# A change to a kernel

A Trainium2 kernel in Tile. Each change is traced through the code before it is run; then its result is given, and at the end why.

## The inputs

From the reference program:

~~~python
D_MODEL = 1024
BATCH = 1
SEQ = 512
DEPTH = 2
N_BRANCH = 4
BRANCH_WIDTH = 256
HEAD_DIM = 64
N_HEADS = BRANCH_WIDTH // HEAD_DIM
MLA_Q_RANK = 256
MLA_KV_RANK = 128
MLA_NOPE_DIM = 64
MLA_ROPE_DIM = 32
MLA_V_DIM = BRANCH_WIDTH // N_HEADS
ROPE_BASE = 10000.0
CONV_CH = BRANCH_WIDTH
CONV_WIDTH = 31
FORGET_BIAS_INIT = 3.0
Q_BLOCK = 128
N_GROUPS = 4
EXPERTS_PER_GROUP = 8
N_EXPERTS = N_GROUPS * EXPERTS_PER_GROUP
TOP_K = 2
EXPERT_FF = 256
ROW_BLOCK = 128
NORM_EPS = 1e-5
IN_SPLITS = (MLA_Q_RANK, MLA_KV_RANK, MLA_ROPE_DIM, 3 * BRANCH_WIDTH, 2 * CONV_CH, 3 * BRANCH_WIDTH, N_HEADS, N_BRANCH * D_MODEL)
N_IN = sum(IN_SPLITS)
kernel_name = 'hybrid_mla_stickbreak_conformer_fox_hiermoe'
~~~

The reference program's inputs, by name, type and shape:

~~~text
x: float32 [1, 512, 1024]
positions: int32 [1, 512]
w_in: float32 [2, 1024, 6564]
b_gate: float32 [2, 4096]
b_forget: float32 [2, 4]
mla_q_norm: float32 [2, 256]
mla_kv_norm: float32 [2, 128]
mla_w_uq: float32 [2, 256, 384]
mla_w_ukv: float32 [2, 128, 512]
conv_w: float32 [2, 31, 256]
conv_b: float32 [2, 256]
conv_ln_g: float32 [2, 256]
conv_ln_b: float32 [2, 256]
w_branch: float32 [2, 4, 256, 1024]
w_o: float32 [2, 1024, 1024]
ln1_g: float32 [2, 1024]
ln1_b: float32 [2, 1024]
w_router_group: float32 [2, 1024, 4]
b_router_group: float32 [2, 4]
w_router_expert: float32 [2, 1024, 32]
b_router_expert: float32 [2, 32]
w_exp_gate: float32 [2, 32, 1024, 256]
w_exp_up: float32 [2, 32, 1024, 256]
w_exp_down: float32 [2, 32, 256, 1024]
ln2_g: float32 [2, 1024]
ln2_b: float32 [2, 1024]
~~~

## The kernel

This version passes the check below. Parts that the changes do not touch are left out, as marked.

~~~python
from contextlib import ExitStack
import numpy as np
import concourse.bass as bass
import concourse.tile as tile
from concourse import mybir
from concourse._compat import with_exitstack
F32 = mybir.dt.float32
F32R = mybir.dt.float32r
BF = mybir.dt.bfloat16
I32 = mybir.dt.int32
AF = mybir.ActivationFunctionType
OP = mybir.AluOpType
AX = mybir.AxisListType
ENG = mybir.EngineType
PSUM = bass.MemoryType.PSUM
DRAM = bass.MemoryType.DRAM
L = 2
S = 512
D = 1024
KD = D // 128
ALPHA = float((2.0 * L) ** 0.25)
EPS = 1e-5
NEG = -1e30
NE = 32
SLOTS = 1024
CAP = 128
BOUND = "offsets follow from counts of the router's choices, which add up to the number of slots"
C_ID, C_SUF, C_STRICT, C_STEP, C_CAUS, C_DIAG, C_PRE, C_MISC = 0, 128, 256, 384, 896, 1024, 1152, 1280
C_REV, C_IO = C_MISC + 64, C_MISC + 96
NC_COLS = C_IO + 128
P_GB, P_CW, P_CB, P_CG, P_CBETA, P_QN, P_KN, P_FB, P_L1G, P_L1B = 0, 32, 94, 96, 98, 100, 102, 103, 104, 112
NP_COLS = 120
GC = 1280
TWO_PI_HI = 6.28125
TWO_PI_MID = float(np.float32(2 * np.pi - 6.28125) // np.float32(2.0 ** -20) * 2.0 ** -20)
TWO_PI_LO = float(2 * np.pi - 6.28125 - TWO_PI_MID)
MAGIC = float(1.5 * 2 ** 23)
class Op:
    def __init__(self, f=None, h=None, l=None):
        self.f, self.h, self.l = f, h, l
    def __getitem__(self, ix):
        g = lambda a: None if a is None else a[ix]
        return Op(g(self.f), g(self.h), g(self.l))
def consts_array():
# ... lines 45 to 67 left out
    c[:, C_IO:C_IO + 128] = i
    return c
@with_exitstack
def mixer_moe_kernel(ctx: ExitStack, tc: tile.TileContext, a, out, dbg=None):
    nc = tc.nc
    PE, ACT, DVE, POOL, SP = nc.tensor, nc.scalar, nc.vector, nc.gpsimd, nc.sync
    consts = ctx.enter_context(tc.tile_pool(name="consts", bufs=1))
    small = ctx.enter_context(tc.tile_pool(name="small", bufs=2))
    ps = ctx.enter_context(tc.tile_pool(name="ps", bufs=2, space=PSUM))
    dram = ctx.enter_context(tc.tile_pool(name="dram", bufs=1, space=DRAM))
    MR, HLB, UB = 3, 4, 23
    ER, HG, HD = 7, 5, 3
    ROWS = 48
    def pool(name, side="left"):
        p = tc.tile_pool(name=name, bufs=1, side=side, reuse_waits="tile")
        return p, p.__enter__()
    def close(p):
        p.__exit__(None, None, None)
    def mm(o, x, y, start, stop):
        if x.h is not None and y.h is not None:
            PE.matmul(o, x.h, y.h, start=start, stop=False)
            PE.matmul(o, x.h, y.l, start=False, stop=False)
            PE.matmul(o, x.l, y.h, start=False, stop=stop)
        else:
            PE.matmul(o, x.f, y.f, start=start, stop=stop)
    def group(o, pairs):
        for i, (x, y) in enumerate(pairs):
            mm(o, x, y, i == 0, i == len(pairs) - 1)
    def split(h, l, src, scale=1.0):
        ACT.activation(h, src, AF.Copy, scale=scale)
        if scale == 1.0:
            DVE.tensor_tensor(l, src, h, op=OP.subtract)
        else:
            DVE.scalar_tensor_tensor(l, src, scale, h, op0=OP.mult, op1=OP.subtract)
    def pbank(tag, bufs):
        return ps.tile([128, 512], F32, name="ps_" + tag, tag=tag, bufs=bufs)
    def ps_mm():
        return pbank("mm", 3)
    def ps_s():
        return pbank("s", 2)
    def ps_t():
        return pbank("t", 1)
    def ps_p():
        return pbank("p", 1)
    def ps_y():
        return pbank("y", 1)
    class Stream:
        def __init__(self, pl, tag, bufs, width):
            self.pl, self.tag, self.bufs, self.width = pl, tag, bufs, width
            self.todo, self.have = [], []
        def add(self, src):
            self.todo.append(src)
        def fill(self):
            while self.todo and len(self.have) < self.bufs - 1:
                src = self.todo.pop(0)
                n = src.shape[-1]
                r = self.pl.tile([128, self.width], F32, name=self.tag, tag=self.tag, bufs=self.bufs)
                SP.dma_start(r[:, :n], src)
                self.have.append(r[:, :n])
        def get(self):
            self.fill()
            r = self.have.pop(0)
            self.fill()
            return r
    def split_chunk(pl, src, width, bufs):
        n = src.shape[-1]
        h = pl.tile([128, width], F32R, name="wh", tag="wh", bufs=bufs)
        l = pl.tile([128, width], F32R, name="wl", tag="wl", bufs=bufs)
        split(h[:, :n], l[:, :n], src)
        return h[:, :n], l[:, :n]
    def split_group(pl, raw, c):
        nk = raw.shape[-1] // c // 2
        hs = []
        for q in range(2):
            h, l = split_chunk(pl, raw[:, q * nk * c:(q + 1) * nk * c], GC, HLB)
            hs.append((h.rearrange("p (k c) -> p k c", c=c), l.rearrange("p (k c) -> p k c", c=c)))
        return lambda k, c0, c1: Op(h=hs[k // nk][0][:, k % nk, c0:c1], l=hs[k // nk][1][:, k % nk, c0:c1])
    def weave(main, *fillers):
        done = [0] * len(fillers)
        for i, f in enumerate(main):
            f()
            for q, fl in enumerate(fillers):
                upto = (i + 1) * len(fl) // len(main)
                while done[q] < upto:
                    fl[done[q]]()
                    done[q] += 1
    cst = consts.tile([128, NC_COLS], F32, name="cst")
    SP.dma_start(cst, a["consts"])
    ident = cst[:, C_ID:C_ID + 128]
    neg_suf = cst[:, C_SUF:C_SUF + 128]
# ... lines 158 to 160 left out
    bfc = consts.tile([128, 4, 128], BF, name="bfc")
# ... lines 162 to 164 left out
    ones_b = consts.tile([128, 128], BF, name="ones_b")
    DVE.memset(ones_b, 1.0)
    ones_n = consts.tile([128, 128], F32, name="ones_n")
    DVE.memset(ones_n, -1.0)
    ones_256 = consts.tile([128, 128], F32, name="ones_256")
    DVE.memset(ones_256, 1.0 / 256)
    ones_128 = consts.tile([128, 128], F32, name="ones_128")
    DVE.memset(ones_128, 1.0 / 128)
    x_dram = dram.tile([S, D], F32, name="x_dram")
    x1_dram = dram.tile([S, D], F32, name="x1_dram")
    ys_dram = dram.tile([SLOTS + CAP, D], F32, name="ys_dram")
    cos_t = consts.tile([128, S], F32, name="cos_t")
    sin_t = consts.tile([128, S], F32, name="sin_t")
    def mixer(l, wpool_, wts, raws, xpool, xh, xl, par):
        X = Op(h=xh, l=xl)
        mpool, mp = pool("macc", "right")
        macc = mp.tile([128, KD, S], F32, name="macc")
        ypool, yp = pool("ypool", "right")
        att, ap = pool("att", "right")
        for src in (a["w_sbv"][l], a["wz"][l, 0], a["wz"][l, 1], a["wz"][l, 2], a["wz"][l, 3], a["wz"][l, 4],
                    a["w_ckv"][l], a["w_uqkv"][l]):
            raws.add(src)
        for dp in range(4):
            raws.add(a["wg"][l, 1, dp])
        for src in (a["wz"][l, 5], a["wz"][l, 6], a["w_foxv"][l]):
            raws.add(src)
        for n in (0, 2, 3):
            for dp in range(4):
                raws.add(a["wg"][l, n, dp])
        for q in range(4):
            raws.add(a["w_o"][l, q])
        def tmp(name="u", n=S):
            return ap.tile([128, n], F32, name=name, tag="u" if n == S else name, bufs=UB if n == S else 2)
        def v_put(v, t, p):
            if t % 2 == 0:
                v.append(tmp("v"))
            ACT.activation(v[t // 2][:, t % 2 * 256:t % 2 * 256 + 256], p[:, :256], AF.Copy)
        def v_get(v, t, h):
            return v[t // 2][:, t % 2 * 256 + h * 64:t % 2 * 256 + h * 64 + 64]
        def zgroup(evac, c=256, widths=(128, 128)):
            w = []
            def load():
                w.append(split_group(wts, raws.get(), c))
            def col(i):
                def f():
                    p = ps_mm()
                    c0 = sum(widths[:i])
                    group(p[:widths[i]], [(w[0](k, c0, c0 + widths[i]), X[:, k]) for k in range(KD)])
                    evac(i, p)
                return f
            return [load] + [col(i) for i in range(len(widths))]
        def vgroup(v):
            w = []
            def load():
                w.append(split_group(wts, raws.get(), 256))
            def tok(t):
                def f():
                    p = ps_mm()
                    group(p[:, :256], [(X[:, k, t * 128:(t + 1) * 128], w[0](k, 0, 256)) for k in range(KD)])
                    v_put(v, t, p)
                return f
            return [load] + [tok(t) for t in range(4)]
        def ahead(*groups):
            steps = []
            for i, g in enumerate(groups):
                if i == 0:
                    steps.append(g[0])
                if i + 1 < len(groups):
                    steps.append(groups[i + 1][0])
                steps += g[1:]
            return steps
        def run(steps):
            for f in steps:
                f()
        ys = {}
        def y_tiles(n):
            ys[n] = Op(h=yp.tile([128, 2, S], F32R, name="yh", tag="yh", bufs=3),
                       l=yp.tile([128, 2, S], F32R, name="yl", tag="yl", bufs=3))
        def y_out(n, pr, p):
            if n not in ys:
                y_tiles(n)
            split(ys[n].h[:, pr], ys[n].l[:, pr], p)
        def pv(py, hh, kt, v, h, t, first, last):
            PE.matmul(py[hh * 64:hh * 64 + 64, kt * 128:], v_get(v, kt, h), t, start=first, stop=last,
                      skip_group_check=True)
        def gate_branch(n, first):
            def unit(dp):
                w = []
                def load():
                    w.append(split_group(wts, raws.get(), 256))
                def col(c):
                    def f():
# ... lines 257 to 260 left out
                        sg = tmp("sg")
                        ACT.activation(sg, p, AF.Tanh, scale=0.5, bias=par[:, P_GB + 4 * d + n:P_GB + 4 * d + n + 1])
                        p2 = ps_p()
                        group(p2, [(w[0](KD + q, cs.start, cs.stop), ys[n][:, q]) for q in range(2)])
                        if first:
                            DVE.scalar_tensor_tensor(macc[:, d], sg, 1.0, p2, op0=OP.add, op1=OP.mult)
                        else:
                            DVE.scalar_tensor_tensor(sg, sg, 1.0, p2, op0=OP.add, op1=OP.mult)
                            POOL.tensor_tensor(macc[:, d], macc[:, d], sg, op=OP.add)
                    return f
                return [load, col(0), col(1)]
            return ahead(*[unit(dp) for dp in range(4)])
        def sb_steps(q, k, v):
# ... lines 274 to 277 left out
            def stage_a(i):
# ... lines 279 to 285 left out
                ACT.activation(e[:, :n], pz[:, :n], AF.Abs)
                ACT.activation(e[:, :n], e[:, :n], AF.Exp, scale=-1.0)
                ACT.activation(e[:, :n], e[:, :n], AF.Ln, bias=1.0)
                DVE.scalar_tensor_tensor(e[:, :n], pz[:, :n], 0.0, e[:, :n], op0=OP.max, op1=OP.add)
# ... lines 290 to 307 left out
            def stage_c(i):
                h, kt = items[i]
                if h % 2 == 0 and kt == 3:
                    py[h // 2] = ps_y()
                pv(py[h // 2], h % 2, kt, v, h, st.pop(i)[:, :S - kt * 128], kt == 3, kt == 0)
                if h % 2 and kt == 0:
                    y_out(1, h // 2, py[h // 2])
            def step(i):
                def f():
                    if i < 16:
                        stage_a(i)
                    if 1 <= i < 17:
                        stage_b(i - 1)
                    if i >= 2:
                        stage_c(i - 2)
                return f
            return [step(i) for i in range(18)]
        def softmax_steps(n, qh, kh, rows, scale, v):
            pq = {}
            py = {}
            def score(h, qt):
# ... lines 329 to 332 left out
                mx = small.tile([128, 4], F32, name="mx", bufs=6)
                DVE.tensor_reduce(mx[:, 0:1], p[:, :m], axis=AX.X, op=OP.max)
                DVE.tensor_scalar(mx[:, 1:2], mx[:, 0:1], -scale, None, op0=OP.mult)
                e = tmp("p")
                ACT.activation(e[:, :m], p[:, :m], AF.Exp, scale=scale, bias=mx[:, 1:2], accum_out=mx[:, 2:3])
                DVE.reciprocal(mx[:, 3:4], mx[:, 2:3])
                DVE.tensor_scalar(e[:, :m], e[:, :m], mx[:, 3:4], None, op0=OP.mult)
                pq[h, qt] = e
            tt = {}
            def trans(h, kt):
                m = S - kt * 128
                p = ps_t()
                for qt in range(kt, 4):
                    PE.transpose(p[:, (qt - kt) * 128:(qt - kt + 1) * 128], pq[h, qt][:, kt * 128:(kt + 1) * 128], ident)
                t = tmp("pt")
                if kt % 2:
                    DVE.tensor_copy(t[:, :m], p[:, :m])
                else:
                    ACT.activation(t[:, :m], p[:, :m], AF.Copy)
                tt[h, kt] = t[:, :m]
            def out_(h, kt):
                if h % 2 == 0 and kt == 0:
                    py[h // 2] = ps_y()
                pv(py[h // 2], h % 2, kt, v, h, tt.pop((h, kt)), kt == 0, kt == 3)
                if h % 2 and kt == 3:
                    y_out(n, h // 2, py[h // 2])
            def step(i):
                def f():
                    if i < 16:
                        score(i // 4, i % 4)
                    if 4 <= i < 20:
                        trans((i - 4) // 4, i % 4)
                    if i >= 5:
                        out_((i - 5) // 4, (i - 5) % 4)
                return f
            return [step(i) for i in range(21)]
        def rstd(p):
            v = tmp("var")
            DVE.tensor_scalar(v, p, EPS, None, op0=OP.add)
            rs = tmp("rs")
            ACT.activation(rs, v, AF.Sqrt)
            DVE.reciprocal(rs, rs)
            t = tmp("nt")
            DVE.tensor_tensor(t, rs, rs, op=OP.mult)
            DVE.tensor_tensor(t, t, v, op=OP.mult)
            DVE.tensor_scalar(t, t, -0.5, 1.5, op0=OP.mult, op1=OP.add)
            DVE.tensor_tensor(rs, rs, t, op=OP.mult)
            return rs
        def rms(z, ones):
            p = ps_mm()
            for c, (t, g) in enumerate(z):
                sq = tmp("sq")
                ACT.activation(sq, t, AF.Square)
                PE.matmul(p, ones, sq, start=c == 0, stop=c == len(z) - 1)
            rs = rstd(p)
            for t, g in z:
                DVE.scalar_tensor_tensor(t, t, g, rs, op0=OP.mult, op1=OP.mult)
        def head_evac(eng, dst):
            def f(c, p):
                for hh in range(2):
                    o, i = dst[2 * c + hh][:64], p[hh * 64:hh * 64 + 64]
                    if eng is ACT:
                        ACT.activation(o, i, AF.Copy)
                    else:
                        DVE.tensor_copy(o, i)
            return f
        def rope_tables():
            pi = ap.tile([128, S], I32, name="pi", tag="u", bufs=UB)
            SP.dma_start(pi, a["positions"].to_broadcast([128, S]))
            ang = tmp("ang")
            DVE.tensor_copy(ang, pi)
# ... lines 404 to 421 left out
        def ev_sbq(c, p):
            t = tmp("sbq")
            ACT.activation(t, p, AF.Copy, scale=0.125)
            sbq.append(t)
        def ev_sbk(c, p):
            t = tmp("sbk")
            DVE.tensor_copy(t, p)
            sbk.append(t)
# ... lines 430 to 432 left out
        def ev_z(lst, col):
            def g(c, p):
                t = tmp("z")
                DVE.tensor_copy(t, p)
                lst.append((t, par[:, col + c:col + c + 1]))
            return g
        def ev_ckv(c, p):
            if c == 0:
                ev_z(zk, P_KN)(0, p)
                return
            ACT.activation(f[64:68], p[64:68], AF.Identity, bias=par[64:68, P_FB:P_FB + 1])
            kr2 = tmp("kr2")
            DVE.tensor_tensor(kr[:32], p[:32], cos_t[:32], op=OP.mult)
            DVE.tensor_tensor(kr2[:32], p[32:64], sin_t[32:64], op=OP.mult)
            DVE.tensor_tensor(kr[:32], kr[:32], kr2[:32], op=OP.add)
        def ev_cva(c, p):
            t = tmp("cva")
            ACT.activation(t, p, AF.Copy)
            cva.append(t)
        def ev_cvg(c, p):
            g = tmp("cvg")
            ACT.activation(g, p, AF.Exp, scale=-1.0)
            DVE.tensor_scalar(g, g, 1.0, None, op0=OP.add)
            DVE.reciprocal(g, g)
            h = tmp("cvh", S + 30)
            DVE.memset(h[:, :30], 0.0)
            DVE.tensor_tensor(h[:, 30:], cva[c], g, op=OP.mult)
            cvh.append(h)
# ... lines 461 to 469 left out
            def tap(c, j):
                def g():
                    w = par[:, P_CW + c * 31 + j:P_CW + c * 31 + j + 1]
                    if j == 0:
                        cacc.append(tmp("cacc"))
                        DVE.tensor_scalar(cacc[c], cvh[c][:, :S], w, par[:, P_CB + c:P_CB + c + 1],
                                          op0=OP.mult, op1=OP.add)
                    else:
                        DVE.scalar_tensor_tensor(cacc[c], cvh[c][:, j:j + S], w, cacc[c], op0=OP.mult, op1=OP.add)
                return g
            return [tap(c, j) for c in range(2) for j in range(31)]
        def conv_norm():
# ... lines 482 to 493 left out
            for c in range(2):
                DVE.tensor_tensor(cacc[c], cacc[c], rs, op=OP.mult)
                ACT.activation(cacc[c], cacc[c], AF.Silu, scale=par[:, P_CG + c:P_CG + c + 1],
                               bias=par[:, P_CBETA + c:P_CBETA + c + 1])
                split(ys[2].h[:, c], ys[2].l[:, c], cacc[c])
# ... lines 499 to 501 left out
        qn = [z[0] for z in zq]
        wu = raws.get()
        wk = wu[:, 1024:1536]
        v = []
# ... lines 506 to 511 left out
        def qmm(c):
            p = ps_mm()
            for k in range(2):
                PE.matmul(p, wu[:, k * 512 + c * 128:k * 512 + (c + 1) * 128], qn[k], start=k == 0, stop=k == 1)
            return p
        r1, r2 = tmp("r1"), tmp("r2")
        DVE.tensor_tensor(r1, qmm(2), cos_t, op=OP.mult)
        DVE.tensor_tensor(r2, qmm(3), sin_t, op=OP.mult)
        for c in range(2):
# ... lines 521 to 524 left out
            for h in (2 * c, 2 * c + 1):
                DVE.tensor_tensor(qh[h][64:96], r1[32 * h:32 * h + 32], r2[32 * h:32 * h + 32], op=OP.add)
                ACT.activation(kh[h][64:96], kr[:32], AF.Copy)
        ACT.preload_act_table_set("exp_and_others")
        weave(softmax_steps(0, qh, kh, 96, float(96 ** -0.5), v), gate_branch(1, True), conv_taps())
# ... lines 530 to 535 left out
        ACT.activation(e[64:68], f[64:68], AF.Abs)
        ACT.activation(e[64:68], e[64:68], AF.Exp, scale=-1.0)
        ACT.activation(e[64:68], e[64:68], AF.Ln, bias=1.0)
        DVE.scalar_tensor_tensor(f[64:68], f[64:68], 0.0, e[64:68], op0=OP.min, op1=OP.subtract)
# ... lines 540 to 549 left out
        for h in range(4):
            ACT.activation(kh[h][64:65], p[32 * h:32 * h + 1], AF.Copy, scale=-8.0)
            DVE.memset(qh[h][64:65], 1.0)
        conv_norm()
# ... lines 554 to 556 left out
        run(gate_branch(3, False))
        close(att)
        close(ypool)
        close(xpool)
        lg = small.tile([128, 4, 36], F32, name="lg", bufs=1)
        rpool, rp = pool("rpool")
        mh = rp.tile([128, KD, S], F32R, name="mh")
        ml = rp.tile([128, KD, S], F32R, name="ml")
        for d in range(KD):
            split(mh[:, d], ml[:, d], macc[:, d], 0.5)
        M = Op(h=mh, l=ml)
        close(mpool)
        wo = []
        wpool, wp = pool("wo", "right")
        for q in range(4):
            raw = raws.get()
            for c in range(2):
                h = wp.tile([128, 2, 512], F32R, name=f"woh{q}{c}")
                lo = wp.tile([128, 2, 512], F32R, name=f"wol{q}{c}")
                split(h, lo, raw[:, c * 1024:(c + 1) * 1024].rearrange("p (k n) -> p k n", n=512))
                wo.append(Op(h=h, l=lo))
        lng = rp.tile([128, D], F32, name="lng")
        lnb = rp.tile([128, D], F32, name="lnb")
        SP.dma_start(lng, a["ln1_g"][l:l + 1].to_broadcast([128, D]))
        SP.dma_start(lnb, a["ln1_b"][l:l + 1].to_broadcast([128, D]))
        wr = rp.tile([128, KD, 36], F32, name="wr")
        SP.dma_start(wr, a["w_router"][l])
        br = rp.tile([128, 36], F32, name="br")
        SP.dma_start(br, a["b_router"][l:l + 1].to_broadcast([128, 36]))
        xsrc = a["x"] if l == 0 else x_dram
        r = []
        for t in range(4):
            r.append(None)
        def load_r(t):
            r[t] = rp.tile([128, D], F32, name="r", bufs=3)
            SP.dma_start(r[t], xsrc[t * 128:(t + 1) * 128])
        load_r(0)
        load_r(1)
        def normalize(x):
            st = small.tile([128, 2, 6], F32, name="st", bufs=3)
            mv = small.tile([128, 4], F32, name="mv", bufs=3)
            for c in range(2):
                DVE.bn_stats(st[:, c], x[:, c * 512:(c + 1) * 512])
            DVE.bn_aggr(mv[:, 0:2], st)
            ACT.activation(mv[:, 2:3], mv[:, 1:2], AF.Sqrt, bias=eps_t)
            DVE.reciprocal(mv[:, 2:3], mv[:, 2:3])
            DVE.tensor_scalar(x, x, mv[:, 0:1], mv[:, 2:3], op0=OP.subtract, op1=OP.mult)
        for t in range(4):
            if t + 2 < 4:
                load_r(t + 2)
            for hf in range(2):
                p = ps_mm()
                group(p, [(M[:, k, t * 128:(t + 1) * 128], wo[hf * 4 + k // 2][:, k % 2]) for k in range(KD)])
                rv = r[t][:, hf * 512:(hf + 1) * 512]
                DVE.scalar_tensor_tensor(rv, rv, ALPHA, p, op0=OP.mult, op1=OP.add)
            normalize(r[t])
            xt = rp.tile([128, KD, 128], F32, name="xt", bufs=1)
            for hf in range(2):
# ... lines 615 to 617 left out
                for k in range(hf * 4, hf * 4 + 4):
                    pk, gk, bk = (p[:, k % 4 * 128:k % 4 * 128 + 128], par[:, P_L1G + k:P_L1G + k + 1],
                                  par[:, P_L1B + k:P_L1B + k + 1])
                    if hf:
                        ACT.activation(xt[:, k], pk, AF.Identity, scale=gk, bias=bk)
                    else:
                        DVE.tensor_scalar(xt[:, k], pk, gk, bk, op0=OP.mult, op1=OP.add)
            p = ps_t()
            for k in range(KD):
                PE.matmul(p[:, :36], xt[:, k], wr[:, k], start=k == 0, stop=k == KD - 1)
            DVE.tensor_tensor(lg[:, t], p[:, :36], br, op=OP.add)
            DVE.tensor_tensor(r[t], r[t], lng, op=OP.mult)
            DVE.tensor_tensor(r[t], r[t], lnb, op=OP.add)
            SP.dma_start(x1_dram[t * 128:(t + 1) * 128], r[t])
            if dbg is not None and l == 0:
                SP.dma_start(dbg["x1"][t * 128:(t + 1) * 128], r[t])
        close(wpool)
        close(rpool)
        close(wpool_)
        return lg
    def bc(x, shape):
        return x.to_broadcast(shape)
    def route(lg, keep, rt):
        T = lambda name, shape, dt=F32, p=rt: p.tile([128] + list(shape), dt, name=name)
# ... lines 642 to 646 left out
        def first_max(e, rev, n, name, o):
            mx = T(name + "m", [4, 1], p=keep)
            DVE.tensor_reduce(mx[:, :, 0], e, axis=AX.X, op=OP.max)
            DVE.tensor_tensor(o, e, bc(mx, [128, 4, n]), op=OP.is_ge)
            DVE.tensor_tensor(o, o, bc(rev[:, None, :], [128, 4, n]), op=OP.mult)
            mi = T(name + "i", [4, 1])
            DVE.tensor_reduce(mi[:, :, 0], o, axis=AX.X, op=OP.max)
            DVE.tensor_tensor(o, o, bc(mi, [128, 4, n]), op=OP.is_equal)
            return mx
        gsel = T("gsel", [4, 4])
        gm = first_max(lg[:, :, 0:4], rev4, 4, "g", gsel)
        DVE.tensor_scalar(gsel, gsel, -NEG, NEG, op0=OP.mult, op1=OP.add)
        ml = T("ml", [4, NE])
        DVE.tensor_tensor(ml.rearrange("p t (g j) -> p t g j", j=8),
                          lg[:, :, 4:36].rearrange("p t (g j) -> p t g j", j=8),
                          bc(gsel[:, :, :, None], [128, 4, 4, 8]), op=OP.add)
        oo = T("oo", [2, 4, NE])
# ... lines 664 to 686 left out
        slot = T("slot", [2, 4])
        DVE.tensor_reduce(slot, prod, axis=AX.X, op=OP.add)
        sloti = small.tile([128, 2, 4], I32, name="sloti")
        DVE.tensor_copy(sloti, slot)
        lowi = T("lowi", [2, 4, 1], I32)
        DVE.tensor_scalar(lowi[:, :, :, 0], sloti, 127, None, op0=OP.bitwise_and)
        hii = T("hii", [2, 4, 1], I32)
        DVE.tensor_scalar(hii[:, :, :, 0], sloti, 7, None, op0=OP.arith_shift_right)
        low = T("low", [2, 4, 1])
        DVE.tensor_copy(low, lowi)
# ... lines 697 to 712 left out
        toki = small.tile([128, 8], I32, name="toki")
# ... lines 714 to 716 left out
        regs = small.tile([1, 84], I32, name="regs")
        DVE.memset(regs, 0)
        DVE.tensor_copy(regs[:, 0:64], tb[0:1].rearrange("p q e -> p (q e)"))
        return toki, sloti, regs, (gm, m1, m2, cnb, tb)
    def route_late(lg, keep, regs, gm, m1, m2, cnb, tb):
        T = lambda name, shape, dt=F32: keep.tile([128] + list(shape), dt, name=name)
# ... lines 723 to 726 left out
        w1 = small.tile([128, 4, 1], F32, name="w1")
        w2 = small.tile([128, 4, 1], F32, name="w2")
        nvb = keep.tile([128, 2, 128], F32, name="nvb", tag="jb")
        tn = T("tn", [2, NE])
        def a_():
            DVE.tensor_tensor(ge, lg[:, :, 0:4], bc(gm, [128, 4, 4]), op=OP.subtract)
            DVE.tensor_tensor(d2, m2, m1, op=OP.subtract)
            DVE.tensor_scalar(nvb[:32, 0], cnb[:32], float(CAP), None, op0=OP.is_gt)
            for q in (2, 3):
                DVE.tensor_scalar(nvb[:32, 1], cnb[:32], float(q * CAP), None, op0=OP.is_gt)
                DVE.tensor_tensor(nvb[:32, 0], nvb[:32, 0], nvb[:32, 1], op=OP.add)
            ACT.activation(ge, ge, AF.Exp)
            ACT.activation(d2, d2, AF.Exp)
        def b_():
            p = ps_p()
            PE.matmul(p[:, 0:32], nvb[:32, 0], cst[:32, C_PRE:C_PRE + 32], start=True, stop=True)
            PE.matmul(p[:, 32:64], nvb[:32, 0], ident[:32, :32], start=True, stop=True)
            gsum = T("gsum", [4, 1])
            DVE.tensor_reduce(gsum[:, :, 0], ge, axis=AX.X, op=OP.add)
            DVE.tensor_scalar(w1, d2, 1.0, None, op0=OP.add)
            DVE.tensor_tensor(w1, w1, gsum, op=OP.mult)
            DVE.reciprocal(w1, w1)
            DVE.tensor_tensor(w2, d2, w1, op=OP.mult)
            DVE.tensor_copy(tn, p[:, :64].rearrange("p (q e) -> p q e", e=NE))
        def c_():
# ... lines 752 to 771 left out
            DVE.tensor_copy(regs[:, 66:82], ov[:1].rearrange("p a b -> p (a b)"))
        return w1, w2, (a_, b_, c_)
    def moe(l, lg):
        epool, ep = pool("est", "right")
        est = Stream(ep, "er", ER, 2048)
        gu = lambda e, c: est.add(a["w_gu"][l, e, :, c * 2048:(c + 1) * 2048])
        for e in range(2):
            gu(e, 0)
            gu(e, 1)
        for e in range(NE):
            if e > 0 and e + 1 < NE:
                gu(e + 1, 0)
            est.add(a["w_dn"][l, e])
            if e > 0 and e + 1 < NE:
                gu(e + 1, 1)
        spool, sp_ = pool("spool", "right")
        xs = sp_.tile([128, KD, SLOTS + CAP], F32, name="xs")
        apool, xa = pool("xa")
        kpool, keep = pool("keep")
        rpool, rt = pool("route")
        st = {}
        late = []
        raws = {}
        splits = {}
        def weights(key, c, eng=DVE):
            if c % 2 == 0:
                raws[key, c // 2] = est.get()
            src = raws[key, c // 2][:, c % 2 * 1024:c % 2 * 1024 + 1024]
            tag, bufs = ("g", HG) if c < 4 else ("d", HD)
            xp = xa if c < 4 else xb
            h = xp.tile([128, 1024], F32R, name=tag + "h", tag=tag + "h", bufs=bufs)
            lo = xp.tile([128, 1024], F32R, name=tag + "l", tag=tag + "l", bufs=bufs)
            if c < 4:
                ACT.activation(h, src, AF.Copy)
            else:
                POOL.tensor_scalar(h, src, 1.0, 0.0, op0=OP.mult, op1=OP.add)
            eng.tensor_tensor(lo, src, h, op=OP.subtract)
            splits[key, c] = Op(h=h.rearrange("p (k n) -> p k n", n=512), l=lo.rearrange("p (k n) -> p k n", n=512))
        def down_weights(key):
            for c in (4, 5):
                weights(key, c, POOL)
        def window(key, sl):
            xw = xa.tile([128, 2, KD, CAP], F32R, name="xw", tag="xw", bufs=2)
            split(xw[:, 0], xw[:, 1], xs[:, :, sl])
            st[key] = dict(X=Op(h=xw[:, 0], l=xw[:, 1]))
        def gemm(key, c):
            s_ = st[key]
            if c == 0:
                s_["p"] = ps_mm()
            w = splits.pop((key, c))
            for kk in range(2):
                k = c * 2 + kk
                mm(s_["p"], s_["X"][:, k], w[:, kk], k == 0, k == KD - 1)
        def hidden(key):
            s_ = st[key]
            p = s_["p"]
            sg = xb.tile([128, 256], F32, name="sg", tag="sg", bufs=2)
            ACT.activation(sg, p[:, :256], AF.Silu)
            DVE.tensor_tensor(sg, sg, p[:, 256:512], op=OP.mult)
            s_["sg"] = sg
        def hidden_t(key):
            s_ = st[key]
            pt = ps_t()
            for c in range(2):
                PE.transpose(pt[:, c * 128:(c + 1) * 128], s_["sg"][:, c * 128:(c + 1) * 128], ident)
            ht = xb.tile([128, 2, 2, 128], F32R, name="ht", tag="ht", bufs=2)
            split(ht[:, 0], ht[:, 1], pt[:, :256].rearrange("p (c n) -> p c n", n=128))
            s_["ht"] = Op(h=ht[:, 0], l=ht[:, 1])
        def down(key, off, cnt):
            s_ = st.pop(key)
            ob = xb.tile([128, D], F32, name="ob", tag="ob", bufs=2)
            w = [splits.pop((key, 4 + c)) for c in range(2)]
            for hf in range(2):
                p = ps_s()
                group(p, [(s_["ht"][:, c], w[c][:, hf]) for c in range(2)])
                if hf:
                    DVE.tensor_copy(ob[:, 512:], p)
                else:
                    ACT.activation(ob[:, :512], p, AF.Copy)
            if cnt is None:
                SP.dma_start(ys_dram[bass.ds(off, CAP)], ob)
            else:
                SP.dma_start(ys_dram[bass.ds(off, ROWS)], ob[:ROWS])
                late.append((off, cnt, ob))
        def write_late():
            if late:
                off, cnt, ob = late.pop()
                SP.dma_start(ys_dram[bass.ds(off + ROWS, CAP - ROWS)], ob[ROWS:], cond=cnt > ROWS)
        def val(col, engines, hi):
            return nc.values_load(regs[0:1, col], engines=engines, min_val=0, max_val=hi,
                                  skip_runtime_bounds_check_because=BOUND)
        def start(e):
            window(e, bass.ds(val(slice(e, e + 1), (ENG.DVE, ENG.Activation), SLOTS), CAP))
        with tc.manual_schedule():
            for c in range(4):
                weights(0, c, POOL)
            weights(1, 0, POOL)
            toki, sloti, regs, kept = route(lg, keep, rt)
            if dbg is not None and l == 0:
                SP.dma_start(dbg["regs"], regs)
                SP.dma_start(dbg["sloti"], sloti)
            gs = []
            for j in range(8):
                g = rt.tile([128, D], F32, name="g", bufs=8)
                gs.append(g)
                POOL.indirect_dma_start(out=g, out_offset=None, in_=x1_dram[:, :],
                                        in_offset=bass.IndirectOffsetOnAxis(ap=toki[:, j:j + 1], axis=0),
                                        bounds_check=S - 1, oob_is_err=False)
            POOL.memset(xs[:, :, SLOTS:], 0.0)
            for j in range(8):
                for hf in range(2):
                    p = ps_s()
                    for k in range(4):
                        PE.transpose(p[:, k * 128:(k + 1) * 128], gs[j][:, (hf * 4 + k) * 128:(hf * 4 + k + 1) * 128],
                                     ident)
                    (ACT.copy if hf else DVE.tensor_copy)(xs[:, hf * 4:hf * 4 + 4, j * 128:(j + 1) * 128],
                                                          p.rearrange("p (k c) -> p k c", c=128))
                if j == 0:
                    window(0, slice(0, CAP))
                if j in (3, 5):
                    gemm(0, j // 2 - 1)
            gemm(0, 2)
            gemm(0, 3)
            close(rpool)
            bpool, xb = pool("xb")
            start(1)
            for c in range(1, 4):
                weights(1, c)
            down_weights(0)
            w1, w2, extra = route_late(lg, keep, regs, *kept)
            for e in range(NE):
                hidden(e)
                if e + 2 < NE:
                    start(e + 2)
                for c in range(4):
                    if e + 1 < NE:
                        gemm(e + 1, c)
                    if e + 2 < NE:
                        weights(e + 2, c)
                    if c == 0 and e + 1 < NE:
                        down_weights(e + 1)
                    if c == 1:
                        hidden_t(e)
                        write_late()
                down(e, val(slice(e, e + 1), (ENG.SP,), SLOTS), val(slice(32 + e, 33 + e), (ENG.SP,), SLOTS))
                if 2 <= e < 5:
                    extra[e - 2]()
            write_late()
        nv = nc.values_load(regs[0:1, 64:65], min_val=0, max_val=7, skip_runtime_bounds_check_because=BOUND)
        with tc.For_i(0, nv, 1) as j:
            v = val(bass.ds(j + 66, 1), (ENG.DVE, ENG.Activation, ENG.SP), SLOTS)
            ev = val(bass.ds(j + 74, 1), (ENG.SP,), NE - 1)
            for c in range(2):
                est.add(a["w_gu"][l][bass.ds(ev, 1), :, c * 2048:(c + 1) * 2048].rearrange("o p c -> p (o c)"))
            est.add(a["w_dn"][l][bass.ds(ev, 1)].rearrange("o p c -> p (o c)"))
            window("o", bass.ds(v, CAP))
            for c in range(4):
                weights("o", c)
                gemm("o", c)
            down_weights("o")
            hidden("o")
            hidden_t("o")
            down("o", v, None)
        for p in (bpool, kpool, apool, spool, epool):
            close(p)
        return w1, w2, sloti
    def combine(l, w1, w2, sloti, fin):
        cp = fin
        last = l == L - 1
        xt, yt = [], []
        for t in range(4):
            x1 = cp.tile([128, D], F32, name="x1", bufs=4)
            SP.dma_start(x1, x1_dram[t * 128:(t + 1) * 128])
            xt.append(x1)
            for q in range(2):
                y = cp.tile([128, D], F32, name="y", bufs=8)
                POOL.indirect_dma_start(out=y, out_offset=None, in_=ys_dram[:SLOTS],
                                        in_offset=bass.IndirectOffsetOnAxis(ap=sloti[:, q, t:t + 1], axis=0),
                                        bounds_check=SLOTS - 1, oob_is_err=False)
                yt.append(y)
        lng = cp.tile([128, D], F32, name="lng2")
        lnb = cp.tile([128, D], F32, name="lnb2")
        SP.dma_start(lng, a["ln2_g"][l:l + 1].to_broadcast([128, D]))
        SP.dma_start(lnb, a["ln2_b"][l:l + 1].to_broadcast([128, D]))
        for t in range(4):
            x1 = xt[t]
            ACT.activation(x1, x1, AF.Copy, scale=ALPHA)
            for q, w in ((0, w1), (1, w2)):
                DVE.scalar_tensor_tensor(x1, yt[2 * t + q], w[:, t], x1, op0=OP.mult, op1=OP.add)
            st = small.tile([128, 2, 6], F32, name="st", bufs=3)
            mv = small.tile([128, 4], F32, name="mv", bufs=3)
            for c in range(2):
                DVE.bn_stats(st[:, c], x1[:, c * 512:(c + 1) * 512])
            DVE.bn_aggr(mv[:, 0:2], st)
            ACT.activation(mv[:, 2:3], mv[:, 1:2], AF.Sqrt, bias=eps_t)
            DVE.reciprocal(mv[:, 2:3], mv[:, 2:3])
            DVE.scalar_tensor_tensor(mv[:, 3:4], mv[:, 0:1], -1.0, mv[:, 2:3], op0=OP.mult, op1=OP.mult)
            ACT.activation(x1, x1, AF.Identity, scale=mv[:, 2:3], bias=mv[:, 3:4])
            DVE.tensor_tensor(x1, x1, lng, op=OP.mult)
            (POOL if t < 3 else DVE).tensor_tensor(x1, x1, lnb, op=OP.add)
            yield t, x1
    def x_tiles():
        wpool, wts = pool("wts")
        raws = Stream(wts, "raw", MR, 2 * GC)
        xpool, xp = pool("xpool")
        return wpool, wts, raws, xpool, xp.tile([128, KD, S], F32R, name="xh"), xp.tile([128, KD, S], F32R, name="xl")
    wpool, wts, raws, xpool, xh, xl = x_tiles()
    for q in range(2):
        raws.add(a["xT"][:, q * 2048:(q + 1) * 2048])
    for q in range(2):
        raw = raws.get()
        for c in range(2):
            k0 = q * 4 + c * 2
            split(xh[:, k0:k0 + 2], xl[:, k0:k0 + 2],
                  raw[:, c * 1024:(c + 1) * 1024].rearrange("p (k n) -> p k n", n=S))
    for l in range(L):
        par = small.tile([128, NP_COLS], F32, name="par")
        SP.dma_start(par, a["params"][l])
        DVE.tensor_scalar(par[:, P_GB:P_GB + 32], par[:, P_GB:P_GB + 32], 0.5, None, op0=OP.mult)
        lg = mixer(l, wpool, wts, raws, xpool, xh, xl, par)
        w1, w2, sloti = moe(l, lg)
        last = l == L - 1
        if not last:
            wpool, wts, raws, xpool, xh, xl = x_tiles()
        fpool, fin = pool("fin", "right")
        for t, x2 in combine(l, w1, w2, sloti, fin):
            if last:
                SP.dma_start(out[t * 128:(t + 1) * 128], x2)
                continue
            SP.dma_start(x_dram[t * 128:(t + 1) * 128], x2)
            if dbg is not None:
                SP.dma_start(dbg["x2"][t * 128:(t + 1) * 128], x2)
            for hf in range(2):
                p = ps_s()
                for k in range(4):
                    PE.transpose(p[:, k * 128:(k + 1) * 128],
                                 x2[:, (hf * 4 + k) * 128:(hf * 4 + k + 1) * 128], ident)
                split(xh[:, hf * 4:hf * 4 + 4, t * 128:(t + 1) * 128],
                      xl[:, hf * 4:hf * 4 + 4, t * 128:(t + 1) * 128], p.rearrange("p (k c) -> p k c", c=128))
        close(fpool)
def layout(inp):
    g = {k: np.asarray(v) for k, v in inp.items()}
    c = np.ascontiguousarray
    w = g["w_in"].reshape(L, KD, 128, -1).transpose(0, 2, 1, 3)
    cols = lambda lo, hi: c(w[..., lo:hi]).reshape(L, 128, -1)
    gates = w[..., 2468:].reshape(L, 128, KD, 4, 4, 256).transpose(0, 3, 4, 1, 2, 5)
    wbr = g["w_branch"].reshape(L, 4, 2, 128, 4, 256).transpose(0, 1, 4, 3, 2, 5)
    wg = np.concatenate([gates, wbr], axis=4).reshape(L, 4, 4, 128, 10 * 256)
    head = np.stack([cols(416, 672), cols(672, 928), cols(1184, 1440), cols(1440, 1696), cols(0, 256),
                     cols(1696, 1952), cols(1952, 2208)], axis=1)
    uq = g["mla_w_uq"].reshape(L, 2, 128, 4, 96).transpose(0, 2, 1, 3, 4)
    uq_r = uq[..., 64:]
    uq_s = np.concatenate([uq_r[..., 16:], uq_r[..., :16]], axis=-1)
    w_uq = np.concatenate([uq[..., :64].reshape(L, 128, 2, 256), uq_r.reshape(L, 128, 2, 128),
                           uq_s.reshape(L, 128, 2, 128)], axis=-1)
    ukv = g["mla_w_ukv"].reshape(L, 128, 4, 128)
    col = lambda v, n: v.reshape(L, n, 128).transpose(0, 2, 1)
    params = np.zeros((L, 128, NP_COLS), np.float32)
    params[:, :, P_GB:P_GB + 32] = g["b_gate"].reshape(L, 4, KD, 128).transpose(0, 3, 2, 1).reshape(L, 128, 32)
    params[:, :, P_CW:P_CW + 62] = g["conv_w"].reshape(L, 31, 2, 128).transpose(0, 3, 2, 1).reshape(L, 128, 62)
    params[:, :, P_CB:P_CB + 2] = col(g["conv_b"], 2)
    params[:, :, P_CG:P_CG + 2] = col(g["conv_ln_g"], 2)
    params[:, :, P_CBETA:P_CBETA + 2] = col(g["conv_ln_b"], 2)
    params[:, :, P_QN:P_QN + 2] = col(g["mla_q_norm"], 2)
    params[:, :, P_KN:P_KN + 1] = col(g["mla_kv_norm"], 1)
    params[:, 64:68, P_FB] = g["b_forget"]
    params[:, :, P_L1G:P_L1G + 8] = col(g["ln1_g"], 8)
    params[:, :, P_L1B:P_L1B + 8] = col(g["ln1_b"], 8)
    wr = np.concatenate([g["w_router_group"], g["w_router_expert"]], axis=-1)
    kp = lambda v: v.reshape(L, NE, KD, 128, 256).transpose(0, 1, 3, 2, 4)
    return {
        "x": c(g["x"][0]),
        "xT": c(g["x"][0].T.reshape(KD, 128, S).transpose(1, 0, 2)).reshape(128, KD * S),
        "positions": c(g["positions"]),
        "consts": consts_array(),
        "params": params,
        "wz": c(head),
        "wg": c(wg),
        "w_ckv": c(np.concatenate([w[..., 256:416], w[..., 400:416], w[..., 384:400], w[..., 2464:2468]], axis=-1)).reshape(L, 128, -1),
        "w_sbv": cols(928, 1184),
        "w_foxv": cols(2208, 2464),
        "w_uqkv": c(np.concatenate([w_uq.reshape(L, 128, 1024), ukv[..., :64].reshape(L, 128, 256),
                                    ukv[..., 64:].reshape(L, 128, 256)], axis=-1)),
        "w_o": c(g["w_o"].reshape(L, 2, 2, 2, 128, 2, 512).transpose(0, 5, 1, 4, 2, 3, 6)).reshape(L, 4, 128, 2048),
        "ln1_g": c(g["ln1_g"]), "ln1_b": c(g["ln1_b"]), "ln2_g": c(g["ln2_g"]), "ln2_b": c(g["ln2_b"]),
        "b_router": c(np.concatenate([g["b_router_group"], g["b_router_expert"]], axis=-1)),
        "w_router": c(wr.reshape(L, KD, 128, 36).transpose(0, 2, 1, 3)),
        "w_gu": c(np.concatenate([kp(g["w_exp_gate"]), kp(g["w_exp_up"])], axis=-1)).reshape(L, NE, 128, KD * 512),
        "w_dn": c(g["w_exp_down"].reshape(L, NE, 2, 128, D).transpose(0, 1, 3, 2, 4)).reshape(L, NE, 128, 2 * D),
    }
def kernel(**inputs):
# ... lines 1063 to 1066 left out
    for name, v in layout(inputs).items():
        arrays[f"in_{name}_dram"] = v
        aps[name] = nc.dram_tensor(f"in_{name}_dram", v.shape, mybir.dt.from_np(v.dtype), kind="ExternalInput").ap()
    out = nc.dram_tensor("out_0_dram", (S, D), F32, kind="ExternalOutput").ap()
# ... lines 1071 to 1075 left out
~~~

## The check

Each version is built for the chip and then run in the instruction-level simulator with its race detector on. The run must end, and the outputs must be finite and agree with the reference within bounds. A version can fail by a data race, a semaphore race, a deadlock, NaN or inf, wrong values, a read of memory that it has not written, or a refusal by the build. The simulator fills memory that was never written with NaN and refuses most reads of bytes that still belong to an earlier tile. Tile gives a tile its slot at its first write; tiles of one tag take their slots in the order in which the code first writes them, while other ready work may be reordered; a deadlock over slots is found when the kernel is built. The race detector takes semaphore waits and drains, with what follows from them, as order. Queue order serves between TensorE's matmuls and transposes, except in the row-tile case below; on another engine it does not order a compute instruction's write after an earlier compute instruction's read, whatever the distance. It also counts as data races, when nothing orders them, two engines on one PSUM bank and 32-partition quadrant, reads included; two matmuls from different row tiles of one tiling mode into one bank and quadrant; and two Pool instructions in which different Q7 cores both read or both write the same 16 partitions, the cores being counted from each operand's start partition. A wait on an engine's compute instruction covers its earlier compute instructions. Most reads of SBUF or PSUM bytes last written under another tensor's name are refused, padding included.

## Change 1, to the kernel above

~~~diff
--- before.py
+++ after.py
@@ -77,7 +77,7 @@
     dram = ctx.enter_context(tc.tile_pool(name="dram", bufs=1, space=DRAM))
     MR, HLB, UB = 3, 4, 23
     ER, HG, HD = 7, 5, 3
-    ROWS = 48
+    ROWS, PRE = 48, 7
     def pool(name, side="left"):
         p = tc.tile_pool(name=name, bufs=1, side=side, reuse_waits="tile")
         return p, p.__enter__()
@@ -114,15 +114,16 @@
     class Stream:
         def __init__(self, pl, tag, bufs, width):
             self.pl, self.tag, self.bufs, self.width = pl, tag, bufs, width
-            self.todo, self.have = [], []
+            self.todo, self.have, self.issued, self.limit, self.queue = [], [], 0, 1 << 30, SP
         def add(self, src):
             self.todo.append(src)
         def fill(self):
-            while self.todo and len(self.have) < self.bufs - 1:
+            while self.todo and len(self.have) < self.bufs - 1 and self.issued < self.limit:
+                self.issued += 1
                 src = self.todo.pop(0)
                 n = src.shape[-1]
                 r = self.pl.tile([128, self.width], F32, name=self.tag, tag=self.tag, bufs=self.bufs)
-                SP.dma_start(r[:, :n], src)
+                self.queue.dma_start(r[:, :n], src)
                 self.have.append(r[:, :n])
         def get(self):
             self.fill()
@@ -793,15 +794,16 @@
         late = []
         raws = {}
         splits = {}
-        def weights(key, c, eng=DVE):
-            if c % 2 == 0:
-                raws[key, c // 2] = est.get()
-            src = raws[key, c // 2][:, c % 2 * 1024:c % 2 * 1024 + 1024]
+        def weights(key, c, eng=DVE, src=None, copy=ACT):
+            if src is None:
+                if c % 2 == 0:
+                    raws[key, c // 2] = est.get()
+                src = raws[key, c // 2][:, c % 2 * 1024:c % 2 * 1024 + 1024]
             tag, bufs = ("g", HG) if c < 4 else ("d", HD)
             xp = xa if c < 4 else xb
             h = xp.tile([128, 1024], F32R, name=tag + "h", tag=tag + "h", bufs=bufs)
             lo = xp.tile([128, 1024], F32R, name=tag + "l", tag=tag + "l", bufs=bufs)
-            if c < 4:
+            if copy is ACT:
                 ACT.activation(h, src, AF.Copy)
             else:
                 POOL.tensor_scalar(h, src, 1.0, 0.0, op0=OP.mult, op1=OP.add)
@@ -809,7 +811,10 @@
             splits[key, c] = Op(h=h.rearrange("p (k n) -> p k n", n=512), l=lo.rearrange("p (k n) -> p k n", n=512))
         def down_weights(key):
             for c in (4, 5):
-                weights(key, c, POOL)
+                if key < NE - 2:
+                    weights(key, c, POOL, copy=POOL)
+                else:
+                    weights(key, c)
         def window(key, sl):
             xw = xa.tile([128, 2, KD, CAP], F32R, name="xw", tag="xw", bufs=2)
             split(xw[:, 0], xw[:, 1], xs[:, :, sl])
@@ -862,6 +867,7 @@
                                   skip_runtime_bounds_check_because=BOUND)
         def start(e):
             window(e, bass.ds(val(slice(e, e + 1), (ENG.DVE, ENG.Activation), SLOTS), CAP))
+        est.limit = PRE
         with tc.manual_schedule():
             for c in range(4):
                 weights(0, c, POOL)
@@ -878,6 +884,9 @@
                                         in_offset=bass.IndirectOffsetOnAxis(ap=toki[:, j:j + 1], axis=0),
                                         bounds_check=S - 1, oob_is_err=False)
             POOL.memset(xs[:, :, SLOTS:], 0.0)
+            est.limit, est.queue = 1 << 30, POOL
+            est.fill()
+            est.queue = SP
             for j in range(8):
                 for hf in range(2):
                     p = ps_s()
@@ -916,48 +925,50 @@
                 down(e, val(slice(e, e + 1), (ENG.SP,), SLOTS), val(slice(32 + e, 33 + e), (ENG.SP,), SLOTS))
                 if 2 <= e < 5:
                     extra[e - 2]()
+                if e == NE - 2:
+                    write_late()
+                    x1 = [ep.tile([128, 2, D], F32, name="x1p", tag="er", bufs=ER) for t in range(2)]
+                    for t in range(2):
+                        SP.dma_start(x1[t], x1_dram[t * 256:(t + 1) * 256].rearrange("(t p) d -> p t d", p=128))
+                    ln = ep.tile([128, 2, D], F32, name="ln", tag="er", bufs=ER)
+                    SP.dma_start(ln[:, 0], a["ln2_g"][l:l + 1].to_broadcast([128, D]))
+                    SP.dma_start(ln[:, 1], a["ln2_b"][l:l + 1].to_broadcast([128, D]))
             write_late()
         nv = nc.values_load(regs[0:1, 64:65], min_val=0, max_val=7, skip_runtime_bounds_check_because=BOUND)
         with tc.For_i(0, nv, 1) as j:
             v = val(bass.ds(j + 66, 1), (ENG.DVE, ENG.Activation, ENG.SP), SLOTS)
             ev = val(bass.ds(j + 74, 1), (ENG.SP,), NE - 1)
-            for c in range(2):
-                est.add(a["w_gu"][l][bass.ds(ev, 1), :, c * 2048:(c + 1) * 2048].rearrange("o p c -> p (o c)"))
-            est.add(a["w_dn"][l][bass.ds(ev, 1)].rearrange("o p c -> p (o c)"))
             window("o", bass.ds(v, CAP))
-            for c in range(4):
-                weights("o", c)
-                gemm("o", c)
-            down_weights("o")
+            for c in range(6):
+                src = xa.tile([128, 1024], F32, name="orw", tag="gh", bufs=HG)
+                w = a["w_gu"][l] if c < 4 else a["w_dn"][l]
+                SP.dma_start(src, w[bass.ds(ev, 1), :, c % 4 * 1024:(c % 4 + 1) * 1024].rearrange("o p c -> p (o c)"))
+                weights("o", c, src=src)
+                if c < 4:
+                    gemm("o", c)
             hidden("o")
             hidden_t("o")
             down("o", v, None)
-        for p in (bpool, kpool, apool, spool, epool):
+        for p in (bpool, kpool, apool, spool):
             close(p)
-        return w1, w2, sloti
-    def combine(l, w1, w2, sloti, fin):
-        cp = fin
+        return w1, w2, sloti, x1, ln, ep, epool
+    def combine(l, w1, w2, sloti, xp, ln, ep, epool):
         last = l == L - 1
-        xt, yt = [], []
+        lng, lnb = ln[:, 0], ln[:, 1]
+        yt = []
         for t in range(4):
-            x1 = cp.tile([128, D], F32, name="x1", bufs=4)
-            SP.dma_start(x1, x1_dram[t * 128:(t + 1) * 128])
-            xt.append(x1)
+            y = ep.tile([128, 2, D], F32, name="y", tag="er", bufs=ER)
             for q in range(2):
-                y = cp.tile([128, D], F32, name="y", bufs=8)
-                POOL.indirect_dma_start(out=y, out_offset=None, in_=ys_dram[:SLOTS],
+                POOL.indirect_dma_start(out=y[:, q], out_offset=None, in_=ys_dram[:SLOTS],
                                         in_offset=bass.IndirectOffsetOnAxis(ap=sloti[:, q, t:t + 1], axis=0),
                                         bounds_check=SLOTS - 1, oob_is_err=False)
-                yt.append(y)
-        lng = cp.tile([128, D], F32, name="lng2")
-        lnb = cp.tile([128, D], F32, name="lnb2")
-        SP.dma_start(lng, a["ln2_g"][l:l + 1].to_broadcast([128, D]))
-        SP.dma_start(lnb, a["ln2_b"][l:l + 1].to_broadcast([128, D]))
+            yt.append(y)
+        for t in range(2):
+            ACT.activation(xp[t], xp[t], AF.Copy, scale=ALPHA)
         for t in range(4):
-            x1 = xt[t]
-            ACT.activation(x1, x1, AF.Copy, scale=ALPHA)
+            x1 = xp[t // 2][:, t % 2]
             for q, w in ((0, w1), (1, w2)):
-                DVE.scalar_tensor_tensor(x1, yt[2 * t + q], w[:, t], x1, op0=OP.mult, op1=OP.add)
+                DVE.scalar_tensor_tensor(x1, yt[t][:, q], w[:, t], x1, op0=OP.mult, op1=OP.add)
             st = small.tile([128, 2, 6], F32, name="st", bufs=3)
             mv = small.tile([128, 4], F32, name="mv", bufs=3)
             for c in range(2):
@@ -989,12 +1000,11 @@
         SP.dma_start(par, a["params"][l])
         DVE.tensor_scalar(par[:, P_GB:P_GB + 32], par[:, P_GB:P_GB + 32], 0.5, None, op0=OP.mult)
         lg = mixer(l, wpool, wts, raws, xpool, xh, xl, par)
-        w1, w2, sloti = moe(l, lg)
+        moved = moe(l, lg)
         last = l == L - 1
         if not last:
             wpool, wts, raws, xpool, xh, xl = x_tiles()
-        fpool, fin = pool("fin", "right")
-        for t, x2 in combine(l, w1, w2, sloti, fin):
+        for t, x2 in combine(l, *moved):
             if last:
                 SP.dma_start(out[t * 128:(t + 1) * 128], x2)
                 continue
@@ -1008,7 +1018,7 @@
                                  x2[:, (hf * 4 + k) * 128:(hf * 4 + k + 1) * 128], ident)
                 split(xh[:, hf * 4:hf * 4 + 4, t * 128:(t + 1) * 128],
                       xl[:, hf * 4:hf * 4 + 4, t * 128:(t + 1) * 128], p.rearrange("p (k c) -> p k c", c=128))
-        close(fpool)
+        close(moved[-1])
 def layout(inp):
     g = {k: np.asarray(v) for k, v in inp.items()}
     c = np.ascontiguousarray
~~~

### Trace

1. The diff, in order.
   - `ROWS, PRE = 48, 7`: a new constant.
   - `Stream`: gains `issued`, `limit` and `queue`; loads go out on `self.queue`.
   - `weights`: gains `src` and `copy`; the engine of the high half is now chosen by `copy`, not by `c`.
   - `down_weights`: POOL does keys below 30. Keys 30 and 31 take the defaults, ACT copy and DVE subtract, into tags `dh`/`dl`, which have `HD` = 3 slots.
   - `est.limit = PRE` before routing; after the gathers the limit is lifted and one `fill` goes to POOL's queue.
   - At `e == NE - 2`: `write_late`, two `x1p` tiles and one `ln` tile of tag `er` are loaded on SP.
   - Overflow loop: raw weights go into `orw` tiles of tag `gh`; no stream.
   - `combine`: reads `xp`, `ln` and four `y` tiles of tag `er`. Pool `fin` is gone, and `epool` closes after `combine`.

2. Does the limited stream lose or reorder a load? The first `get` fills six, pops tile 0, then issues the seventh: `issued` = 7. The gets of tiles 1 and 2 leave four in `have`. After the gathers, the fill on POOL issues indices 7 and 8, taking `have` to six. Their slots held tiles 0 and 1, whose readers are the four `weights(0, c, POOL)` calls before them. Then `est.queue = SP`. `todo` pops in the old order, so the index of every tile is unchanged; this closes.

3. Do `x1p`, `ln` and `y` fit tag `er`? The stream has 96 loads, indices 0 to 95, ending gu(31,0) = 92, dn30 = 93, gu(31,1) = 94, dn31 = 95. All are fetched by `down_weights(31)` at e = 30, c = 0. The new tiles are 96, 97 and 98, over the slots of 89 to 91 (gu(30,0), dn29, gu(30,1)), all read earlier. The `y` tiles 99 to 102 take the slots of 92 to 95. Seven slots carry seven live tiles. A `[128, 2, D]` tile is 8 KiB per partition, the same as a raw tile.

4. Are the indices right? `x1_dram[t * 256:(t + 1) * 256].rearrange("(t p) d -> p t d", p=128)` puts row 256t + 128t' + p at `[p, t']`, on the DRAM side. `xp[t // 2][:, t % 2]` therefore reads row block t. `ln[:, 0]` and `ln[:, 1]` are each written in full, and both halves of each `y` are gathered. `ACT.activation(xp[t], xp[t], AF.Copy, scale=ALPHA)` covers both halves once. Values agree.

5. Is the overflow loop sound? Per trip, `gh` gets `orw0, h0, orw1, h1, orw2`, filling its five slots; `h2` takes the slot of `orw0`, which is read out by then. `orw4` can take the slot of `h1`, released by `gemm("o", 1)`; `orw5` can take that of `orw2`. For c = 4 and 5, `c % 4 * 1024` picks columns 0 and 1024 of `w_dn`, matching the former chunks. `ev` is loaded for SP, which issues the DMA. `down_weights("o")`, which would compare a string with an integer, is no longer called.

6. Can the `dh` copies move to ACT? Two tiles per key, three slots, so (key, 4) has index 2·key and (key, 5) has 2·key + 1.
   - First trip, e = 0: (1,4) is index 2 in a free slot; (1,5) is index 3 and takes the slot of (0,4), read by `down(0)` at the end of this trip. POOL waits there.
   - Middle trip, e = 15: (16,5) is index 33, over index 30 = (15,4), read by `down(15)`. POOL waits again, with no POOL work in the way of `down(15)`.
   - e = 29: `down_weights(30)` now uses ACT. (30,4) is index 60, over index 57 = (28,5), freed by `down(28)`. (30,5) is index 61, over index 58 = (29,4), freed only by the matmuls of `down(29)`.

7. What must `down(29)` have? Its `group(p, [(s_["ht"][:, c], w[c][:, hf]) ...])` reads `ht`, written by `hidden_t(29)` at c = 1. That calls `split(ht[:, 0], ht[:, 1], ...)`, whose first instruction is `ACT.activation(h, src, AF.Copy)`, and the DVE subtraction reads `h`. In code order ACT has, in trip 29: Silu of `hidden(29)`, `start(31)`'s window split, the copy for (31,0), the copy for (30,4), the copy for (30,5), the copy for (31,1), then the `ht` copy. So ACT's (30,5) copy waits on PE's `down(29)`, which waits on the `ht` copy further down ACT's own queue. The Trainium skill's PSUM page calls the ScalarE queue strict FIFO, so an instruction ahead that waits is not passed.

8. Could the builder place the `ht` copy ahead? Outside a manual block ready work may be reordered. This loop is inside `with tc.manual_schedule():`, and its code is interleaved by hand. As a test of code order per engine, the other uses were checked. `gh` index 4(e+2)+c reuses (e, 3) for c = 0 and (e+1, c-1) for c above 0, whose gemms all stand earlier. `xw` for e + 2 reuses key e's window, whose gemms are done. On SP, the load over the slot of dn(e+1) waits for POOL's (e+1,5), then for `down(e)`; nothing later on SP feeds that. So the old code runs under code order per engine, the blocked `dh` copy being on POOL, which has nothing else to do for that trip. Only the new copies put the wait ahead of its own supplier. What `manual_schedule` does exactly is not stated; if it let ready ACT work pass, the cycle would vanish.

9. Does key 31 behave alike? At e = 30, (31,5) is index 63, over index 60 = (30,4), freed by `down(30)`, behind `hidden_t(30)`'s ACT copy. The cycle is the same. `dl` has three slots too, so DVE's subtract for (30,5) also waits for `down(29)`, ahead of DVE's half of the `ht` split: a second cycle.

10. Remaining places. `epool` is on the right side and `spool`, opened after it, closes first, so the order nests. Seven 8 KiB tiles replace a `fin` of 4 + 8 + 2 tiles of 4 KiB, also 56 KiB. The left-side `x_tiles()` opens after the left pools close. Operands of the added ACT, DVE and DMA instructions are all SBUF or DRAM; the F32R halves are written by compute engines, as before.

11. Weighing. Data paths, slot counts and space close. The one open fault is the fourth live tile in a three-slot tag, now written by ACT and DVE ahead of the `ht` split that the freeing `down` needs. With instructions kept in code order inside the manual block, this should stop on every schedule at expert 29, most likely when the build looks for slots. The doubt is how far that block may reorder.

Verdict before the run: it deadlocks (chance of passing: 23 in 100).

### Result

The version deadlocked.

~~~text
DeadlockException: Deadlock detected!
Tile dh_6854 (needed by I-6856, InstActivation from kernel.py::807) is waiting for a slot of tag 'dh' (without tag= or offset=, a tile's tag is its name) of pool 'xb' (bufs=3); all of that tag's slots are held by dh_6760, dh_6764, dh_6850.
If the tiles on a line above must be live at the same time, raise bufs= for their tag or give some of them another tag.
  line 1081, in kernel: with tile.TileContext(nc) as tc:
~~~

## Trying a fix

Step 7 of the trace found this. `dh_6854`, which I-6856 (`InstActivation`) is to write, is key 30's half 5; holders `dh_6760` and `dh_6764` are key 29's halves, `dh_6850` key 30's half 4. The patch puts the ACT and DVE writes of half 5 behind `down`.

~~~diff
--- before.py
+++ after.py
@@ -814,5 +814,5 @@
                 if key < NE - 2:
                     weights(key, c, POOL, copy=POOL)
-                else:
+                elif c == 4:
                     weights(key, c)
         def window(key, sl):
@@ -924,4 +924,6 @@
                         write_late()
                 down(e, val(slice(e, e + 1), (ENG.SP,), SLOTS), val(slice(32 + e, 33 + e), (ENG.SP,), SLOTS))
+                if NE - 3 <= e < NE - 1:
+                    weights(e + 1, 5)
                 if 2 <= e < 5:
                     extra[e - 2]()
~~~

Half 4 still fetches the raw tile at its old place, so stream order holds. Half 5 of keys 30 and 31 now follows `down(29)` and `down(30)`, whose matmuls free its `dh` and `dl` slots, and precedes its own `down`. Raw tiles 93 and 95 are overwritten only by `y` tiles. No space is added. The remaining risk is a fault in the overflow loop or `combine` that the deadlock hid; their slot counts close. Chance of passing: 85 in 100.

The patched version passed the check.

The run confirms that the deadlock is gone and that nothing later in the build or simulation fails; the patched version was not run on a chip. The patch cures the fault and keeps the last two keys' copies on ACT and DVE. It gives up the early split of half 5, which now queues behind the output copies of `down`. Right behind `hidden_t(e)` would also stand after the `ht` split. The run did not test the two hunks separately.

## Why change 1 failed

The deciding rule is that a slot must not wait for work that depends on an instruction further down the waiter's own queue. It follows from the three-slot count, the code order inside `tc.manual_schedule()` and the deadlock that the build found.

The starting kernel had the same three slots. Its high-half copies and subtractions for `dh` and `dl` stood on POOL. `down` of the running trip needs from POOL only its own two halves, which stand ahead of the wait, so the wait stopped no supplier.

On a chip. The build stops while the instructions are being ordered, so no program exists and nothing reaches a chip.

The trace in hindsight. The forecast was right. Steps 6 and 7 decided it, and both hold: index 61 over 58, and ACT's code order in trip 29. The doubt in steps 8 and 11, whether the manual block lets ready ACT work pass a blocked copy, is settled for this case: it did not. Step 9's further cycles, key 31 on ACT and `dl` on DVE, were not reached, since the build stopped first. The patched version has neither, because half 5 of both keys now follows `down`. Its pass also bears out the rest of the change in the simulator, including the stream limit and `combine`. The overflow loop was built, but its trip count `nv` is read at run time and no message shows that its body ran.

To carry over. When a copy into a tag with few slots moves to another engine inside a manually ordered block, find which instruction frees the slot and check that nothing it needs stands later on that same engine.
